# A change to a kernel

A Trainium2 kernel in Tile for eight cores. Each change is traced through the code before it is run; then its result is given, and at the end why.

## The inputs

From the reference program:

~~~python
D_MODEL = 1024
BATCH = 1
SEQ = 128
DEPTH = 1
DEC_BATCH = 1
DEC_SEQ = 256
PAST_LEN = 128
GRID_W = 64
FOURIER_WIDTH = D_MODEL
N_FOURIER_GROUPS = 8
FOURIER_GROUP_DIM = FOURIER_WIDTH // N_FOURIER_GROUPS
N_RET_HEADS = D_MODEL // 256
RET_HEAD_DIM = 128
RET_WIDTH = N_RET_HEADS * RET_HEAD_DIM
CHUNK = 128
IN_WIDTH = FOURIER_WIDTH + 4 * RET_WIDTH + 2 * D_MODEL
N_EXPERTS = 64
N_EXPERT_GROUPS = 8
TOPK_GROUPS = 4
TOP_K = 8
EXPERT_DIM = 256
SHARED_DIM = 256
ROUTED_SCALE = 2.5
ROPE_BASE = 10000.0
EPS = 1e-6
kernel_name = 'hybrid_fnet_retention_moe_diffusion_step'
_drawn_inputs = setup_float32
def setup_float32(seed: int = 0) -> dict:
    key = jax.random.key(0)
    ks = jax.random.split(key, 32)
    f32 = jnp.float32
    n = lambda i, shape, s: jax.random.normal(ks[i], shape, f32) * s
    gam = 1.0 - 2.0 ** (-5.0 - jnp.arange(N_RET_HEADS, dtype=f32))
    decay0 = jnp.log(gam) - jnp.log1p(-gam)
    st_shape = (DEC_BATCH, DEPTH, N_RET_HEADS, RET_HEAD_DIM, RET_HEAD_DIM)
    return {
        'x_prompt': n(0, (BATCH, SEQ, D_MODEL), 1.0),
        'x_sample': n(1, (DEC_BATCH, DEC_SEQ, D_MODEL), 1.0),
        'state_ret_fwd': n(2, st_shape, 0.5),
        'state_ret_bwd': n(3, st_shape, 0.5),
        'c': n(4, (DEC_BATCH, D_MODEL), 1.0),
        'c_ctx': n(5, (D_MODEL,), 1.0),
        'w_ada': n(6, (DEPTH, D_MODEL, 6 * D_MODEL), 0.5 * D_MODEL ** -0.5),
        'b_ada': n(7, (DEPTH, 6 * D_MODEL), 0.02),
        'norm1_g': 1.0 + n(8, (DEPTH, D_MODEL), 0.01),
        'norm2_g': 1.0 + n(9, (DEPTH, D_MODEL), 0.01),
        'w_in': n(10, (DEPTH, D_MODEL, IN_WIDTH), D_MODEL ** -0.5),
        'ret_decay_fwd': decay0[None] + n(11, (DEPTH, N_RET_HEADS), 0.01),
        'ret_decay_bwd': decay0[None] + n(12, (DEPTH, N_RET_HEADS), 0.01),
        'ret_gn_g': 1.0 + n(13, (DEPTH, RET_WIDTH), 0.01),
        'w_four_out': n(14, (DEPTH, FOURIER_WIDTH, D_MODEL), FOURIER_WIDTH ** -0.5),
        'w_ret_out': n(15, (DEPTH, RET_WIDTH, D_MODEL), RET_WIDTH ** -0.5),
        'w_out': n(16, (DEPTH, D_MODEL, D_MODEL), D_MODEL ** -0.5),
        'w_router': n(17, (DEPTH, D_MODEL, N_EXPERTS), D_MODEL ** -0.5),
        'router_bias': n(18, (DEPTH, N_EXPERTS), 0.01),
        'w_exp_gate': n(19, (DEPTH, N_EXPERTS, D_MODEL, EXPERT_DIM), D_MODEL ** -0.5),
        'w_exp_up': n(20, (DEPTH, N_EXPERTS, D_MODEL, EXPERT_DIM), D_MODEL ** -0.5),
        'w_exp_down': n(21, (DEPTH, N_EXPERTS, EXPERT_DIM, D_MODEL), EXPERT_DIM ** -0.5),
        'w_shared_gate': n(22, (DEPTH, D_MODEL, SHARED_DIM), D_MODEL ** -0.5),
        'w_shared_up': n(23, (DEPTH, D_MODEL, SHARED_DIM), D_MODEL ** -0.5),
        'w_shared_down': n(24, (DEPTH, SHARED_DIM, D_MODEL), SHARED_DIM ** -0.5),
        'final_norm_g': 1.0 + n(25, (D_MODEL,), 0.01),
    }
def setup_float32(seed=0):
    import zlib
    import numpy as np
    out = dict(_drawn_inputs(seed))
    spreads = {}
    factors = {'state_ret_fwd': 5.785,
     'state_ret_bwd': 4.86,
     'norm1_g': 5.297,
     'norm2_g': 3.075,
     'ret_gn_g': 6.639,
     'final_norm_g': 5.604}
    for name, (base, spread) in spreads.items():
        noise = np.random.default_rng([zlib.crc32(name.encode()), seed]).standard_normal(out[name].shape)
        drawn = base * np.exp(spread * noise) if base else spread * noise
        out[name] = __import__('jax').numpy.asarray(drawn.astype(out[name].dtype))
    for name, factor in factors.items():
        out[name] = (out[name] * factor).astype(out[name].dtype)
    return out
def setup_inputs():
    return {k: jnp.asarray(v).astype(jnp.bfloat16) for k, v in setup_float32(0).items()}
~~~

## The kernel

This version passes the check below. Parts that the changes do not touch are left out, as marked.

~~~python
import numpy as np
import ml_dtypes
from concourse import mybir, bass
BF = mybir.dt.bfloat16
F32 = mybir.dt.float32
F32R = mybir.dt.float32r
AF = mybir.ActivationFunctionType
ALU = mybir.AluOpType
AX = mybir.AxisListType
PE8 = ("core_a", "core_b", "hbm")
PE4 = ("core_a", "core_b")
EPS = 1e-6
def input_shard_spec():
    return {
        "w_exp_gate": (None, PE8, None, None),
        "w_exp_up": (None, PE8, None, None),
        "w_exp_down": (None, PE8, None, None),
        "state_ret_fwd": (None, None, PE4, None, None),
        "state_ret_bwd": (None, None, PE4, None, None),
        "ret_decay_fwd": (None, PE4),
        "ret_decay_bwd": (None, PE4),
        "ret_gn_g": (None, PE4),
    }
def _bf(a):
    return np.ascontiguousarray(a.astype(np.float32).astype(ml_dtypes.bfloat16))
def _tables():
    nf = 32
    inv = 10000.0 ** (-np.arange(nf, dtype=np.float64) / nf)
    r = np.repeat(np.arange(4), 64).astype(np.float64)
    c = np.tile(np.arange(64), 4).astype(np.float64)
    ang = np.concatenate([r[:, None] * inv, r[:, None] * inv, c[:, None] * inv, c[:, None] * inv], -1)
    cosT, sinT = np.cos(ang).T, np.sin(ang).T
    rot = np.zeros((128, 128))
# ... lines 34 to 37 left out
    def dft(n):
        k = np.arange(n)
        a = 2 * np.pi * np.outer(k, k) / n
        return np.cos(a) / np.sqrt(n), np.sin(a) / np.sqrt(n)
    cd, sd = dft(128)
    c2, s2 = dft(256)
    ident = np.eye(128)
    center = np.eye(128) - 1.0 / 128
    t = np.concatenate([cd, sd, -sd, c2[0:128], -s2[0:128]], 1).astype(np.float32)
    hi = t.astype(ml_dtypes.bfloat16)
    lo = (t - hi.astype(np.float32)).astype(ml_dtypes.bfloat16)
    bf = np.ascontiguousarray(np.concatenate([_bf(ident), _bf(rot.T), _bf(center), hi, lo, _bf(np.triu(np.ones((128, 128))))], 1))
    f32 = np.ascontiguousarray(np.concatenate([cosT, sinT], 1).astype(np.float32))
    return bf, f32
def kernel(tc, ins, outs):
    nc = tc.nc
    G8 = [list(range(8))]
    V, S, T, P = nc.vector, nc.scalar, nc.tensor, nc.gpsimd
    pid = nc.partition_id()
# ... lines 57 to 61 left out
    es = ExitStack()
    sb = es.enter_context(tc.sbuf_pool(name="sb", bufs=1))
    es.enter_context(tc.manual_schedule(engines={mybir.EngineType.SP, mybir.EngineType.Pool}))
    es1 = ExitStack()
    p1 = es1.enter_context(tc.sbuf_pool(name="p1", bufs=1))
    EARLY = set("""idi zz cf win hTh hTl hfull0 hfull1 junk2 ei emx emn darg DT uh ul vec vec2 fh fl fsb s0 sgc
        qh kh ql kl rope_a0 rope_a1 rope_b0 rope_b1 qf kf vh vl sg gsg pTf pTh pTl crs of oh ol osq orr qw ktw ktwl iq rsB""".split())
    def tile(shape, dt, name):
        return (p1 if name in EARLY else sb).tile(shape, dt, name=name)
    vec = tile([73, 128], BF, "vec")
    vec2 = tile([16, 128], BF, "vec2")
    nc.scalar.dma_start(out=vec2[0:8, :], in_=ins["c"][0].rearrange("(a b) -> a b", b=128))
    nc.scalar.dma_start(out=vec2[8:16, :], in_=ins["c_ctx"].rearrange("(a b) -> a b", b=128))
    x_sb = p1.tile([128, 3, 1024], BF, name="x_sb", tag="x_sb")
    wada = ins["w_ada"][0].rearrange("(k p) n -> p k n", p=128)
    wa1 = sb.tile([128, 8, 256], BF, name="wa1", tag="wsd")
    nc.sync.dma_start(out=x_sb[:, 0, :], in_=ins["x_sample"][0][0:128, :])
    nc.sync.dma_start(out=wa1[:], in_=wada[:, :, bass.ds(pid * 256, 256)])
    nc.scalar.dma_start(out=x_sb[:, 1, :], in_=ins["x_sample"][0][128:256, :])
    nc.sync.dma_start(out=x_sb[:, 2, :], in_=ins["x_prompt"][0])
    cb = tile([128, bft.shape[1]], BF, "cb")
    idi = tile([128, 128], F32, "idi")
    P.iota(idi[:], [[1, 128]], base=0, channel_multiplier=-1, allow_small_or_imprecise_dtypes=True)
    ident_t = tile([128, 128], BF, "ident")
    V.tensor_scalar(ident_t[:], idi[:], 0.0, None, ALU.is_equal)
    ident = ident_t[:]
    m1a = tile([128, 8, 4], F32, "m1a")
    rx = tile([128, 8, 200], F32, "rx")
    blk = tc.collective(replica_groups=G8, shared_outs=[m1a[:], rx[:]], sems=2)
    cc = blk.__enter__()
    zt = tile([128, 128], BF, "zt")
    V.memset(zt[:], 0.0)
    zz = tile([128, 512], BF, "zz")
    V.memset(zz[:], 0.0)
    P.dma_start(out=vec[0:48, :], in_=ins["b_ada"][0].rearrange("(a b) -> a b", b=128))
    P.dma_start(out=vec[48:56, :], in_=ins["norm1_g"][0].rearrange("(a b) -> a b", b=128))
    P.dma_start(out=vec[72:73, :], in_=ins["ret_gn_g"][:, :])
    P.dma_start(out=vec[56:64, :], in_=ins["norm2_g"][0].rearrange("(a b) -> a b", b=128))
    P.dma_start(out=vec[64:72, :], in_=ins["final_norm_g"].rearrange("(a b) -> a b", b=128))
    win = tile([128, 8, 896], BF, "win")
    wi = ins["w_in"][0].rearrange("(k p) n -> p k n", p=128)
    def load_qkvg(j):
        nc.sync.dma_start(out=win[:, :, j * 128:(j + 1) * 128], in_=wi[:, :, bass.ds(1024 + 512 * j + hid_ * 128, 128)])
    dec = tile([128, 2], BF, "dec")
    P.dma_start(out=dec[:, 0:1], in_=ins["ret_decay_fwd"][:, :].broadcast_to([128, 1]))
    P.dma_start(out=dec[:, 1:2], in_=ins["ret_decay_bwd"][:, :].broadcast_to([128, 1]))
    cf = tile([128, f32t.shape[1]], F32, "cf")
    s0 = tile([128, 2, 128], BF, "s0")
    xo = tile([48, 1024], BF, "xo")
    wa2 = sb.tile([128, 8, 512], BF, name="wa2", tag="wsg")
# ... lines 112 to 115 left out
    rbias = tile([48, 64], BF, "rbias")
    nc.sync.dma_start(out=win[:, :, 512:640], in_=wi[:, :, bass.ds(pid * 128, 128)])
    def load_mid():
        load_qkvg(0)
        load_qkvg(1)
        nc.sync.dma_start(out=cb[:, 128:], in_=bft_d[:, 128:])
        load_qkvg(2)
        load_qkvg(3)
        nc.sync.dma_start(out=cf[:], in_=f32_d[:, :])
        nc.sync.dma_start(out=s0[:, 0, :], in_=ins["state_ret_fwd"][0, 0, 0])
        nc.sync.dma_start(out=s0[:, 1, :], in_=ins["state_ret_bwd"][0, 0, 0])
        nc.sync.dma_start(out=win[:, :, 640:896], in_=wi[:, :, bass.ds(3072 + pid * 256, 256)])
        nc.sync.dma_start(out=wa2[:], in_=wada[:, :, bass.ds(2048 + pid * 512, 512)])
        nc.sync.dma_start(out=xo[0:32, :], in_=ins["x_sample"][0][bass.ds(pid * 32, 32), :])
        nc.sync.dma_start(out=xo[32:48, :], in_=ins["x_prompt"][0][bass.ds(pid * 16, 16), :])
        nc.sync.dma_start(out=wfo[:], in_=ins["w_four_out"][0].rearrange("(k p) n -> p k n", p=128))
        nc.sync.dma_start(out=wro[:], in_=ins["w_ret_out"][0].rearrange("(k p) n -> p k n", p=128))
        nc.sync.dma_start(out=wout[:], in_=ins["w_out"][0].rearrange("(k p) n -> p k n", p=128))
        nc.sync.dma_start(out=wrt[:], in_=ins["w_router"][0].rearrange("(k p) n -> p k n", p=128))
        nc.sync.dma_start(out=rbias[:], in_=ins["router_bias"][:, :].broadcast_to([48, 64]))
    weg, wed = [], []
    def alloc_experts(pool, es_):
        for e in es_:
            weg.append(pool.tile([128, 8, 512], BF, name=f"weg{e}"))
            wed.append(pool.tile([128, 2, 1024], BF, name=f"wed{e}"))
    def load_expert(e):
        g, d = weg[e], wed[e]
        nc.sync.dma_start(out=g[:, :, 0:256], in_=ins["w_exp_gate"][0, e].rearrange("(k p) n -> p k n", p=128))
        nc.sync.dma_start(out=g[:, :, 256:512], in_=ins["w_exp_up"][0, e].rearrange("(k p) n -> p k n", p=128))
        nc.sync.dma_start(out=d[:], in_=ins["w_exp_down"][0, e].rearrange("(k p) n -> p k n", p=128))
    def hold(e):
        for t_ in (weg[e][0:1, 0, 0:1], weg[e][0:1, 0, 256:257], wed[e][0:1, 0, 0:1]):
            P.memset(t_, 0.0)
    NPRE = 2
    alloc_experts(sb, range(NPRE))
    o = 0
    def nxt(n):
        nonlocal o
        r = cb[:, o:o + n]
        o += n
        return r
    _, rotT, center = [nxt(128) for _ in range(3)]
    TB = []
    for _ in range(2):
        cdsd, msd, c2a, ms2a = nxt(256), nxt(128), nxt(256), nxt(256)
        TB.append(dict(cdsd=cdsd, cd=cdsd[:, 0:128], msd=msd, ce=c2a[:, 0:256:2], co=c2a[:, 1:256:2], se=ms2a[:, 0:256:2], so=ms2a[:, 1:256:2]))
    tri = nxt(128)
    cosT, sinT = cf[:, 0:256], cf[:, 256:512]
    def const(val, dt, name):
        t = tile([128, 128], dt, name)
        V.memset(t[:].bitcast(F32) if dt == F32R else t[:], val)
        return t
    onesf = const(1.0, F32, "onesf")
    def split(hi, lo, src):
        S.copy(hi, src)
        V.tensor_tensor(lo, src, hi, ALU.subtract)
    mhalf = sb.tile([128, 3], F32, name="mhalf")
    P.memset(mhalf[:], -0.5)
    def diag_bcast(out, rs, n, w):
        for t in range(n):
            dg = diagt[0:w, t, 0:w]
            V.tensor_scalar(dg, ident[0:w, 0:w], rs[:, t:t + 1], None, ALU.mult)
            T.matmul(out[:, t * w:(t + 1) * w], onesf[0:w, :], dg, start=True, stop=True)
    diagt = sb.tile([128, 3, 128], F32, name="diagt")
    onec = sb.tile([128, 2], F32R, name="onec")
    V.memset(onec[:].bitcast(F32), 1.0)
    with tc.psum_pool(name="ps1", bufs=1) as ps:
        def pt(shape, dt, tag, bufs):
            return ps.tile(shape, dt, name=tag, tag=tag, bufs=bufs)
        def mod_mm(wt, nt, name, tag):
            mp = pt([128, nt, 2, 2], F32, tag, 1)
            for j in range(nt):
                for k in range(8):
                    T.matmul(mp[:, j], wt[:, k, j * 128:(j + 1) * 128], scTk[:, k], start=(k == 0), stop=(k == 7))
            mlo = tile([128, nt, 2], F32, name + "lo")
            V.tensor_copy(mlo[:], mp[:, :, 1])
            m = tile([128, nt * 2], F32, name)
            V.tensor_tensor(m[:].rearrange("p (t c) -> p t c", c=2), mp[:, :, 0], mlo[:], ALU.add)
            return m
        vT = tile([128, 96], F32, "vT")
# ... lines 196 to 202 left out
        junk3 = p1.tile([128, 1024], BF, name="junk3")
        xT = p1.tile([128, 8, 384], BF, name="xT")
        def xtrans(t):
            xp = pt([128, 8, 128], BF, ("b0", "b1", "b2")[t], 1)
            for d in range(8):
                T.transpose(xp[:, d, :], x_sb[:, t, d * 128:(d + 1) * 128], ident)
            return lambda: S.copy(xT[:, :, t * 128:(t + 1) * 128], xp[:])
        with tc.manual_schedule(engines={mybir.EngineType.PE, mybir.EngineType.DVE, mybir.EngineType.Activation}):
            warm = pt([128, 512], F32, "a0", 1)
            def heat(n, rhs):
                for i in range(n):
                    T.matmul(warm[:, 0:rhs.shape[-1]], zz[:, 0:128], rhs, start=True, stop=True)
# ... lines 215 to 230 left out
            P.memset(win[0:1, 0, 0:1], 0.0)
            cc.wait_inc(cc.sems[0], inc, acquire=[m1a[:]])
            load_mid()
            V.scalar_tensor_tensor(junk2[:, 0:512], x_sb[:, 2, 0:512], 1.0, x_sb[:, 2, 0:512], ALU.mult, ALU.mult, accum_out=ss[:, 2:3])
# ... lines 235 to 254 left out
            def xnorm(d):
                xns[d] = p1.tile([128, 384], F32, name="xn", bufs=3)
                V.tensor_tensor(xns[d][:], xT[:, d, :], rsB[:], ALU.mult)
# ... lines 258 to 262 left out
            for d in range(8):
                hf = p1.tile([128, 384], F32, name="hf", bufs=3)
# ... lines 265 to 270 left out
            dx = sb.tile([128, 2], F32, name="dx")
            V.tensor_copy(dx[:], dec[:])
            dab = sb.tile([128, 2], F32, name="dab")
# ... lines 274 to 277 left out
            lg = sb.tile([128, 2], F32, name="lg")
# ... lines 279 to 289 left out
            DT = tile([128, 512], F32, "DT")
# ... lines 291 to 302 left out
        pay = p1.tile([128, 8, 200], F32, name="pay", tag="x_sb")
        lateb = p1.tile([128, 12, 512], BF, name="lateb")
        def late(a, n, dt):
            v = lateb[:, a:a + n, :].rearrange("p a b -> p (a b)")
            return (v.bitcast(F32) if dt == F32 else v).rearrange("p (t c) -> p t c", t=3)
        def shard(ap384, item, fn):
            fn(pay[:, :, item * 48:item * 48 + 32], ap384[:, 0:256].rearrange("p (s j) -> p s j", s=8))
            fn(pay[:, :, item * 48 + 32:item * 48 + 48], ap384[:, 256:384].rearrange("p (s j) -> p s j", s=8))
        def bank(tag, shape=(128, 384), dt=F32):
            return ps.tile(list(shape), dt, name=tag, tag=tag)
        def proj_step(pp, col, d):
            for h in range(2):
                T.matmul(pp[:], win[:, d, col:col + 128], hT[h][:, d, :], start=(d == 0 and h == 0), stop=(d == 7 and h == 1))
        def mm3(out, lhs, rhs, start=True, stop=True):
            T.matmul(out, lhs[0], rhs[0], start=start, stop=False)
            T.matmul(out, lhs[0], rhs[1], start=False, stop=False)
            T.matmul(out, lhs[1], rhs[0], start=False, stop=stop)
        def tb(n):
            return (TB[0][n], TB[1][n])
        def sl(hl, *ix):
            return (hl[0][ix], hl[1][ix])
        A_ = slice(None)
        with tc.manual_schedule(engines={mybir.EngineType.PE}):
# ... lines 326 to 406 left out
            of = tile([128, 384], F32, "of")
# ... lines 408 to 458 left out
        inc = cc.remote_dma_broadcast_einops(rx[:], pay[:], remote_sem=cc.sems[1], rearrange="R p S f -> S p R f")
# ... lines 460 to 464 left out
        hold(1)
        cc.wait_inc(cc.sems[1], inc, acquire=[rx[:]])
        blk.__exit__(None, None, None)
        nc.sync.dma_start(out=wsg[:, :, 0:256], in_=ins["w_shared_gate"][0].rearrange("(k p) n -> p k n", p=128))
# ... lines 469 to 472 left out
        es1.close()
        p3 = es.enter_context(tc.sbuf_pool(name="p3", bufs=1, reuse_waits="tile"))
        alloc_experts(p3, range(NPRE, 8))
        SHARE = dict(ya="hg", ra="wsg", hgm="wfo", yta="wout", ST="rx", wrx="wro", rps="xoT", yx="wsd", x2="mg", x2q="mg2", x1q="mg2", u="mg", rr="h2T", ub="fx", y="hp", h2f="g1e", yT="h2T", sh_o="sh2e")
        def tile(shape, dt, name):
            if name in SHARE:
                pool = sb if SHARE[name] in ("wfo", "wout", "wsg", "wsd", "wro", "rx") else p3
                return pool.tile(shape, dt, name=name, tag=SHARE[name])
            return p3.tile(shape, dt, name=name)
# ... lines 482 to 484 left out
        blk = tc.collective(replica_groups=G8, shared_outs=[hg[:], cwg[:], sta[:]], sems=3)
        cc = blk.__enter__()
        P2E = {mybir.EngineType.PE, mybir.EngineType.DVE, mybir.EngineType.Activation}
# ... lines 488 to 494 left out
        HF = [slice(0, 4), slice(4, 8)]
# ... lines 496 to 506 left out
        V.tensor_scalar(modT[:, 16:24, :], modT[:, 16:24, :], 0.5, None, ALU.mult)
        def expand(name, src, g=None):
            t = tile([128, 8, 48], F32, name)
            for c, (a, b) in enumerate(((0, 32), (32, 48))):
                s_ = src[:, :, c:c + 1].broadcast_to([128, 8, b - a])
                if g is None:
                    P.tensor_copy(t[:, :, a:b], s_)
                else:
                    V.scalar_tensor_tensor(t[:, :, a:b], s_, 1.0, g.unsqueeze(2).broadcast_to([128, 8, b - a]), ALU.add, ALU.mult)
            return t
        g1e = expand("g1e", modT[:, 16:24, :])
        sh2e = expand("sh2e", modT[:, 24:32, :])
        A2e = expand("A2e", modT[:, 32:40, :], g=vT[:, 56:64])
        g2e = expand("g2e", modT[:, 40:48, :])
        for d in range(8):
            for h in range(2):
# ... lines 523 to 529 left out
        def ri(a):
            return a.rearrange("p (r i) j -> p r i j", i=2)
        mg = tile([128, 8, 48], F32, "mg")
        mg2 = tile([128, 8, 48], F32, "mg2")
        mgb = tile([128, 2, 8, 48], BF, "mgb")
        V.scalar_tensor_tensor(ri(mg2[:]), gv[:, 4:8], 1.0, ri(ro[:]), ALU.add, ALU.mult)
        for h in range(2):
            V.scalar_tensor_tensor(ri(mg[:, HF[h]]), gv[:, 2 * h:2 * h + 2], 1.0, ri(fos[h][:]), ALU.add, ALU.mult)
            V.tensor_tensor(mg[:, HF[h]], mg[:, HF[h]], mg2[:, HF[h]], ALU.add)
            split(mgb[:, 0, HF[h]], mgb[:, 1, HF[h]], mg[:, HF[h]])
        for h in range(2):
            for k in range(4):
# ... lines 542 to 559 left out
        for h in range(2):
            V.tensor_tensor(x1[:, HF[h]], mxs[h][:], g1e[:, HF[h]], ALU.mult)
            V.tensor_tensor(x1[:, HF[h]], x1[:, HF[h]], xoT[:, HF[h]], ALU.add)
            S.activation(x1q[:, HF[h]], x1[:, HF[h]], AF.Square)
            V.tensor_tensor(u[:, HF[h]], x1[:, HF[h]], A2e[:, HF[h]], ALU.mult)
            S.copy(ub[:, 0, HF[h]], u[:, HF[h]])
        for h in range(2):
            V.tensor_tensor(ub[:, 1, HF[h]], u[:, HF[h]], ub[:, 0, HF[h]], ALU.subtract)
        S.copy(srb[:], srp[:])
        wrx = tile([128, 4, 1024], BF, "wrx")
        sh2t = wrx[0:48, 3, :]
        vp = pt([48, 2], F32, "b0", 1)
        lgp = pt([48, 64], F32, "a1", 1)
# ... lines 573 to 577 left out
        for d in range(8):
            T.transpose(htp[:, d * 128:(d + 1) * 128], shb[:, 0, d, :], ident)
        for d in range(4, 8):
            T.matmul(vp[:], x1q[:, d, :], onec[:], start=False, stop=(d == 7))
        for h, d in [(0, d) for d in range(4, 8)] + [(1, d) for d in range(8)]:
            T.matmul(lgp[:], ub[:, h, d, :], wrt[:, d, :], start=False, stop=(h == 1 and d == 7))
        S.copy(sh2t[:, 0:512], htp[:, 0:512])
        utp = pt([48, 1024], BF, "a3", 1)
        for d in range(8):
            T.transpose(utp[:, d * 128:(d + 1) * 128], ub[:, 0, d, :], ident)
        r2 = sb.tile([48, 1], F32, name="r2")
        V.tensor_scalar(r2[:], vp[:, 0:1], 1.0 / 1024, EPS, ALU.mult, ALU.add)
        P.tensor_tensor(r2[:], r2[:], mhalf[0:48, 0:1], ALU.pow)
        V.tensor_copy(sh2t[:, 512:1024], htp[:, 512:1024])
        rp = pt([128, 48], F32, "a0", 1)
        sc = tile([48, 64], F32, "sc")
        V.scalar_tensor_tensor(sc[:], lgp[:], r2[:, 0:1], srb[:], ALU.mult, ALU.add)
        diag_bcast(rp, r2, 1, 48)
        S.activation(sc[:], sc[:], AF.Tanh, scale=0.5)
        hp = tile([48, 1024], BF, "hp")
        for a in (0, 512):
            S.activation(hp[:, a:a + 512], utp[:, a:a + 512], AF.Copy, scale=r2[:, 0:1])
            P.tensor_tensor(hp[:, a:a + 512], hp[:, a:a + 512], sh2t[:, a:a + 512], ALU.add)
        tok = "R (b j) f -> S (R j) b f"
        inc_h = cc.remote_dma_broadcast_einops(hg[:], hp[:], remote_sem=cc.sems[0], repeat=tok, sizes=dict(b=3, j=16))
        rps = tile([128, 8, 48], F32, "rps")[:, 0, :]
        S.copy(rps, rp[:])
        h2f = tile([128, 8, 48], F32, "h2f")
        h2T = tile([128, 8, 48], BF, "h2T")
        V.tensor_scalar(sc[:], sc[:], 0.5, 0.5, ALU.mult, ALU.add)
        bi = tile([48, 64], F32, "bi")
        V.tensor_tensor(bi[:], sc[:], rbias[:], ALU.add)
        m8 = tile([48, 8, 8], F32, "m8")
        for g in range(8):
            V.max(m8[:, g, :], bi[:, g * 8:(g + 1) * 8])
        gs = tile([48, 8], F32, "gs")
        V.tensor_tensor(gs[:], m8[:, :, 0], m8[:, :, 1], ALU.add)
        gm8 = tile([48, 8], F32, "gm8")
        V.max(gm8[:], gs[:])
        V.tensor_scalar(gs[:], gs[:], gm8[:, 3:4], -1e30, ALU.is_lt, ALU.mult)
        V.tensor_tensor(bi[:].rearrange("p (g e) -> p g e", g=8), bi[:].rearrange("p (g e) -> p g e", g=8), gs[:].unsqueeze(2).broadcast_to([48, 8, 8]), ALU.add)
        t8 = tile([48, 8], F32, "t8")
        V.max(t8[:], bi[:])
# ... lines 621 to 625 left out
        V.tensor_scalar(hpc[:], cw[:], cs[:], 2.5, ALU.mult, ALU.mult)
        inc_c = cc.remote_dma_broadcast_einops(cwg[:], hpc[:], remote_sem=cc.sems[1], repeat=tok, sizes=dict(b=3, j=16))
        P.tensor_tensor(h2f[:], u[:], rps.unsqueeze(1).broadcast_to([128, 8, 48]), ALU.mult)
        P.tensor_tensor(h2T[:], h2f[:], sh2e[:], ALU.add)
        cc.wait_inc(cc.sems[0], inc_h, acquire=[hg[:]])
        for e in range(2, 8):
            hold(e)
        cc.wait_inc(cc.sems[1], inc_c, acquire=[cwg[:]])
        for e in range(2, 8):
            load_expert(e)
        inc_s = cc.remote_dma_broadcast_einops(sta[:], st[:], remote_sem=cc.sems[2], repeat="R p f -> S p R f")
        cc.wait_inc(cc.sems[2], inc_s, acquire=[sta[:]])
        blk.__exit__(None, None, None)
        for j in range(2):
            nc.sync.dma_start(out=outs[2 + j][0, 0].rearrange("h p e -> p h e"), in_=sta[:, 0:8:2, j * 128:(j + 1) * 128])
        p2s.__exit__(None, None, None)
    C = 80
    C2 = 32
    NS = 8 * C
    NB = NS // 128
# ... lines 646 to 653 left out
    yta = tile([128, 8192], BF, "yta")
    mo = hgm[:, 5120:8192].rearrange("p (h s d j) -> p h s d j", h=2, s=8, d=4)
    accA = yta[:, 5120:8192].rearrange("p (d t) -> p d t", d=8)
    ysb = [wrx[:, i] for i in range(4)]
    ST = tile([128, NB, 384], BF, "ST")
    Smx = tile([128, 3 * NS], BF, "Smx")
# ... lines 660 to 665 left out
    with tc.psum_pool(name="ps3", bufs=1) as ps, tc.manual_schedule(engines={mybir.EngineType.PE, mybir.EngineType.DVE, mybir.EngineType.Activation}):
        def pt(shape, dt, tag, bufs):
            return ps.tile(shape, dt, name=tag, tag=tag, bufs=bufs)
        V.tensor_copy(ownb[:], cwg[:, :, bass.ds(V.partition_id() * 8, 8)])
        V.tensor_scalar(msk[:], ownb[:], 0.0, None, ALU.is_gt)
        P.memset(yta[:, 5120:8192], 0.0)
        tot = pt([1, 8], F32, "sc", 2)
        for b in range(3):
            T.matmul(tot[:], onesb[:, 0:1], msk[:, b, :], start=(b == 0), stop=(b == 2))
        cum = pt([128, 3, 8], F32, "ga", 2)
        for b in range(3):
            for b2 in range(b):
                T.matmul(cum[:, b, :], onesb[:], msk[:, b2, :], start=(b2 == 0), stop=False)
            T.matmul(cum[:, b, :], tri, msk[:, b, :], start=(b == 0), stop=True)
        V.tensor_reduce(mxc[:], tot[:], AX.X, ALU.max)
        V.tensor_scalar(cnt[:], mxc[:], float(C2 - 1 - C), 0.0, ALU.add, ALU.max)
        V.tensor_tensor(pos[:], cum[:], msk[:], ALU.mult)
        V.tensor_copy(posb[:], pos[:])
        shp = pt([128, 4, 48], F32, "y0", 1)
        for f in range(4):
            for d in range(8):
                T.matmul(shp[:, f, :], wsg[:, d, f * 128:(f + 1) * 128], h2T[:, d, :], start=(d == 0), stop=(d == 7))
        shs = tile([128, 2, 48], F32, "shs")
        S.activation(shs[:], shp[:, 0:2, :], AF.Silu)
        shh = tile([128, 2, 48], BF, "shh")
        V.tensor_tensor(shh[:], shs[:], shp[:, 2:4, :], ALU.mult)
        sho = pt([128, 8, 48], F32, "y1", 1)
        def shared_down():
            for d in range(8):
                for f in range(2):
                    T.matmul(sho[:, d, :], wsd[:, f, d * 128:(d + 1) * 128], shh[:, f, :], start=(f == 0), stop=(f == 1))
        sh_o = tile([128, 8, 48], F32, "sh_o")
        def shared_out():
            V.tensor_tensor(sh_o[:], sho[:], g2e[:], ALU.mult)
            P.tensor_tensor(sh_o[:], sh_o[:], x1[:], ALU.add)
        def extra_round():
            NS2 = 8 * C2
            xg = hgm[:, 0:8 * NS2].rearrange("p (d c) -> p d c", d=8)
            Se = yta[:, 512:512 + 3 * NS2].rearrange("p (b s) -> p b s", b=3)
            We = yta[:, 1536:1536 + 3 * NS2].rearrange("p (b s) -> p b s", b=3)
            V.tensor_copy(posb[:], pos2[:])
            bc = [128, 3, 8, C2]
            Se4, We4 = [a.rearrange("p b (e c) -> p b e c", e=8) for a in (Se, We)]
            V.tensor_tensor(Se4, iotaC[:, 0:C2].unsqueeze(1).unsqueeze(1).broadcast_to(bc), posb[:].unsqueeze(3).broadcast_to(bc), ALU.is_equal)
            V.tensor_tensor(We4, Se4, ownb[:].unsqueeze(3).broadcast_to(bc), ALU.mult)
            for d in range(8):
                gp = pt([128, NS2], F32, "ga", 2)
                for b in range(3):
                    T.matmul(gp[:], hg[:, b, d * 128:(d + 1) * 128], Se[:, b, :], start=(b == 0), stop=(b == 2))
                S.copy(xg[:, d, :], gp[:])
            for k in range(2):
                tp = pt([128, 3, 128], BF, "sc", 2)
                for b in range(3):
                    T.transpose(tp[:, b, :], We[:, b, k * 128:(k + 1) * 128], ident)
                V.tensor_copy(ST[:, k, :], tp[:].rearrange("p b t -> p (b t)"))
            hxs = [yta[0:32, 3072 + 256 * i:3328 + 256 * i] for i in range(2)]
            hTs = [yta[:, 3584 + 2 * C2 * i:3584 + 2 * C2 * (i + 1)].rearrange("p (f c) -> p f c", f=2) for i in range(2)]
            def up(e):
                gu = pt([32, 512], F32, "gu", 2)
                for d in range(8):
                    T.matmul(gu[:], xg[:, d, e * C2:(e + 1) * C2], weg[e][:, d, :], start=(d == 0), stop=(d == 7))
                hx = hxs[e % 2]
                S.activation(hx, gu[:, 0:256], AF.Silu)
                V.tensor_tensor(hx, hx, gu[:, 256:512], ALU.mult)
            def dn(e):
                hx, hT_ = hxs[e % 2], hTs[e % 2]
                tp = pt([128, 2, C2], BF, "sc", 2)
                for f in range(2):
                    T.transpose(tp[:, f, :], hx[:, f * 128:(f + 1) * 128], ident[0:32, 0:32])
                V.tensor_copy(hT_, tp[:])
                for q in range(2):
                    yq = pt([32, 512], F32, f"y{q}", 1)
                    for f in range(2):
                        T.matmul(yq[:], hT_[:, f, :], wed[e][:, f, q * 512:(q + 1) * 512], start=(f == 0), stop=(f == 1))
                    (S.copy, V.tensor_copy)[q](ysb[e // 4][(e % 4) * 32:(e % 4 + 1) * 32, q * 512:(q + 1) * 512], yq[:])
            up(0)
            for e in range(8):
                if e < 7:
                    up(e + 1)
                dn(e)
            for d in range(8):
                sp = pt([128, 384], F32, "ga", 2)
                for k in range(2):
                    T.matmul(sp[:], ysb[k][:, d * 128:(d + 1) * 128], ST[:, k, :], start=(k == 0), stop=(k == 1))
                V.tensor_tensor(accA[:, d, :], sp[:], accA[:, d, :], ALU.add)
        more = nc.values_load(cnt[0:1, 0:1], min_val=0, max_val=384) // C2
        with tc.If(more > 0):
            V.tensor_scalar(pos2[:], pos[:], float(C), None, ALU.subtract)
            with tc.For_i(0, more):
                extra_round()
                V.tensor_scalar(pos2[:], pos2[:], float(C2), None, ALU.subtract)
            V.tensor_copy(posb[:], pos[:])
        shared_down()
        yx = tile([128, 2, 1024], BF, "yx")
        ysb.append(yx[:, 0])
        ra = tile([128, 2, 8, 192], BF, "ra")
        ya = tile([128, 3, 1024], BF, "ya")
        blk = tc.collective(replica_groups=G8, shared_outs=[ra[:], ya[:]], sems=3)
        cc = blk.__enter__()
        def moe_round():
            NS = 8 * C
            NB = NS // 128
            hgat = hgm[:, 0:8 * NS].rearrange("p (d c) -> p d c", d=8)
            ytr = yta[:, 0:8 * NS].rearrange("p (d c) -> p d c", d=8)
            Sf = Smx[:, 0:3 * NS].rearrange("p (b s) -> p b s", b=3)
            Sw = Swx[:, 0:3 * NS].rearrange("p (b s) -> p b s", b=3)
            def gather(e0, e1):
                n = (e1 - e0) * C
                def one(d):
                    gp = pt([128, 4 * C], F32, "ga", 2)
                    for b in range(3):
                        T.matmul(gp[:, 0:n], hg[:, b, d * 128:(d + 1) * 128], Sf[:, b, e0 * C:e1 * C], start=(b == 0), stop=(b == 2))
                    S.copy(hgat[:, d, e0 * C:e1 * C], gp[:, 0:n])
                return [lambda d=d: one(d) for d in range(8)]
            def weighted(e0, e1):
                V.tensor_tensor(Sw_[:, :, e0:e1], Sm[:, :, e0:e1], spread(ownb[:], e0, e1), ALU.mult)
            def transpose_sel(k):
                tp = pt([128, 3, 128], BF, "sc", 2)
                for b in range(3):
                    T.transpose(tp[:, b, :], Sw[:, b, k * 128:(k + 1) * 128], ident)
                V.tensor_copy(ST[:, k, :], tp[:].rearrange("p b t -> p (b t)"))
            hids = {}
            def gate_up(e):
                gu = []
                def one(m):
                    if m == 0:
                        gu.append(pt([128, 4, C], F32, "gu", 2))
                    g_ = gu[0]
                    for d in range(8):
                        T.matmul(g_[:, m, :], weg[e][:, d, m * 128:(m + 1) * 128], hgat[:, d, e * C:(e + 1) * C], start=(d == 0), stop=(d == 7))
                    if m == 3:
                        s1 = p3.tile([128, 2, C], BF, name="s1", bufs=2)
                        S.activation(s1[:], g_[:, 0:2, :], AF.Silu)
                        hid = p3.tile([128, 2, C], BF, name="hid", bufs=2)
                        V.tensor_tensor(hid[:], s1[:], g_[:, 2:4, :], ALU.mult)
                        hids[e] = hid
                return [lambda m=m: one(m) for m in range(4)]
            def down(e):
                def one(q):
                    yp = pt([128, 4, C], F32, f"y{q}", 1)
                    for dd in range(4):
                        d = q * 4 + dd
                        for f in range(2):
                            T.matmul(yp[:, dd, :], wed[e][:, f, d * 128:(d + 1) * 128], hids[e][:, f, :], start=(f == 0), stop=(f == 1))
                    (S.copy, V.tensor_copy)[q](ytr[:, q * 4:q * 4 + 4, e * C:(e + 1) * C], yp[:])
                return [lambda q=q: one(q) for q in range(2)]
            def slots(k):
                tp = pt([128, 1024], BF, "sc", 2)
                for d in range(8):
                    T.transpose(tp[:, d * 128:(d + 1) * 128], ytr[:, d, k * 128:(k + 1) * 128], ident)
                S.copy(ysb[k][:, 0:512], tp[:, 0:512])
                V.tensor_copy(ysb[k][:, 512:1024], tp[:, 512:1024])
            def sc_mm(sp, ks, d, start, stop):
                for k in ks:
                    T.matmul(sp[:], ysb[k][:, d * 128:(d + 1) * 128], ST[:, k, :], start=(start and k == ks[0]), stop=(stop and k == ks[-1]))
            def view(a):
                return a.rearrange("p (b s j) -> p b s j", b=3, s=8)
            def mod_(d):
                return mo[:, d // 4, :, d % 4, :].rearrange("p s (b j) -> p b s j", b=3)
            def scatter_first(ks):
                def one(d):
                    sp = pt([128, 384], F32, "ga", 2)
                    sc_mm(sp, ks, d, True, True)
                    V.tensor_tensor(accA[:, d, :], sp[:], accA[:, d, :], ALU.add)
                return [lambda d=d: one(d) for d in range(8)]
            def run(*lists):
                n = max(len(l) for l in lists)
                done = [0] * len(lists)
                for i in range(n):
                    for x, l in enumerate(lists):
                        while done[x] < len(l) * (i + 1) // n:
                            l[done[x]]()
                            done[x] += 1
            ts = [lambda k=k: transpose_sel(k) for k in range(NB)]
            sl_ = [lambda k=k: slots(k) for k in range(NB)]
            run(gather(0, 4))
            shared_out()
            weighted(0, 4)
            weighted(4, 8)
            run(gate_up(0) + gate_up(1), gather(4, 8))
            run(down(0))
            run(gate_up(2), ts[0:2])
            run(down(1))
            run(gate_up(3), [ts[2], sl_[0]])
            run(down(2))
            run(gate_up(4), ts[3:5])
            run(down(3))
            run(gate_up(5), [sl_[1]])
            run(down(4))
            sl_[2]()
            run(gate_up(6) + down(5) + gate_up(7) + down(6), scatter_first([0, 1, 2]))
            sl_[3]()
            run(down(7))
            sps = {}
            def open_(d):
                sps[d] = pt([128, 384], F32, ("ga", "ga", "gu", "gu")[d % 4], 2)
                sc_mm(sps[d], [3], d, True, False)
            for d in range(4):
                open_(d)
            sl_[4]()
            for d in range(8):
                if d >= 4:
                    open_(d)
                sc_mm(sps[d], [4], d, False, True)
                if d in (1, 5):
                    tm = hgm[:, d * 384:(d + 1) * 384]
                    S.copy(tm, sps[d][:])
                    P.tensor_tensor(mod_(d), view(tm), view(accA[:, d, :]), ALU.add)
                else:
                    V.tensor_tensor(mod_(d), view(sps[d][:]), view(accA[:, d, :]), ALU.add)
        Sm = Smx[:].rearrange("p (b e c) -> p b e c", b=3, e=8)
        Sw_ = Swx[:].rearrange("p (b e c) -> p b e c", b=3, e=8)
        def spread(a, e0, e1):
            return a[:, :, e0:e1].unsqueeze(3).broadcast_to([128, 3, e1 - e0, C])
        for e0 in (0, 4):
            V.tensor_tensor(Sm[:, :, e0:e0 + 4], iotaC[:].unsqueeze(1).unsqueeze(1).broadcast_to([128, 3, 4, C]), spread(posb[:], e0, e0 + 4), ALU.is_equal)
        moe_round()
    with tc.psum_pool(name="ps4", bufs=1) as ps:
        incs = [cc.remote_dma_broadcast_einops(ra[:, h], mo[:, h].rearrange("p s d j -> p s (d j)"), remote_sem=cc.sems[h], rearrange="R p S f -> S p R f") for h in range(2)]
        x2 = tile([128, 8, 48], F32, "x2")
        x2q = tile([128, 8, 48], F32R, "x2q")
        yT = tile([128, 8, 48], BF, "yT")
        vp = ps.tile([48, 2], F32, name="vp")
        yps = [ps.tile([48, 512], BF, name=f"yp{h}") for h in range(2)]
        hot = ps.tile([128, 384], F32, name="hot")
        for i in range(8):
            T.matmul(hot[:], ident, ST[:, 0, :], start=True, stop=True)
        for h in range(2):
            cc.wait_inc(cc.sems[h], incs[h], acquire=[ra[:, h]])
            rp = ps.tile([128, 192], F32, name=f"rp{h}")
            for r in range(8):
                T.matmul(rp[:], ident, ra[:, h, r, :], start=(r == 0), stop=(r == 7))
            dd = slice(h * 4, h * 4 + 4)
            V.tensor_tensor(x2[:, dd], rp[:].rearrange("p (d j) -> p d j", d=4), g2e[:, dd], ALU.mult)
            V.tensor_tensor(x2[:, dd], x2[:, dd], sh_o[:, dd], ALU.add)
            S.activation(x2q[:, dd], x2[:, dd], AF.Square)
            for d in range(h * 4, h * 4 + 4):
                T.matmul(vp[:], x2q[:, d, :], onec[:], start=(d == 0), stop=(d == 7))
        for h in range(2):
            dd = slice(h * 4, h * 4 + 4)
            V.tensor_tensor(yT[:, dd], x2[:, dd], vT[:, 64 + 4 * h:68 + 4 * h].unsqueeze(2).broadcast_to([128, 4, 48]), ALU.mult)
            for d in range(h * 4, h * 4 + 4):
                T.transpose(yps[h][:, d % 4 * 128:(d % 4 + 1) * 128], yT[:, d, :], ident)
        r3 = sb.tile([48, 1], F32, name="r3")
        V.tensor_scalar(r3[:], vp[:, 0:1], 1.0 / 1024, EPS, ALU.mult, ALU.add)
        P.tensor_tensor(r3[:], r3[:], mhalf[0:48, 0:1], ALU.pow)
        y = tile([48, 1024], BF, "y")
        S.activation(y[:, 0:512], yps[0][:], AF.Copy, scale=r3[:, 0:1])
        V.tensor_scalar(y[:, 512:1024], yps[1][:], r3[:, 0:1], None, ALU.mult)
        inc = cc.remote_dma_broadcast_einops(ya[:], y[:], remote_sem=cc.sems[2], repeat=tok, sizes=dict(b=3, j=16))
        cc.wait_inc(cc.sems[2], inc, acquire=[ya[:]])
        blk.__exit__(None, None, None)
    o1 = outs[1][0].rearrange("(s b j) d -> b s j d", s=8, b=2)
    nc.sync.dma_start(out=o1[0], in_=ya[:, 0])
    nc.scalar.dma_start(out=o1[1], in_=ya[:, 1])
    nc.sync.dma_start(out=outs[0][0], in_=ya[:, 2])
    es.close()
~~~

## The check

Each version is built for the chip and then run in the instruction-level simulator with its race detector on. The run must end, and the outputs must be finite and agree with the reference within bounds. A version can fail by a data race, a semaphore race, a deadlock, NaN or inf, wrong values, a read of memory that it has not written, or a refusal by the build. The simulator fills memory that was never written with NaN and refuses most reads of bytes that still belong to an earlier tile. Tile gives a tile its slot at its first write; tiles of one tag take their slots in the order in which the code first writes them, while other ready work may be reordered; a deadlock over slots is found when the kernel is built.

## Change 1, to the kernel above

~~~diff
--- before.py
+++ after.py
@@ -78,7 +78,7 @@
     nc.sync.dma_start(out=x_sb[:, 0, :], in_=ins["x_sample"][0][0:128, :])
     nc.sync.dma_start(out=wa1[:], in_=wada[:, :, bass.ds(pid * 256, 256)])
     nc.scalar.dma_start(out=x_sb[:, 1, :], in_=ins["x_sample"][0][128:256, :])
-    nc.sync.dma_start(out=x_sb[:, 2, :], in_=ins["x_prompt"][0])
+    nc.scalar.dma_start(out=x_sb[:, 2, :], in_=ins["x_prompt"][0])
     cb = tile([128, bft.shape[1]], BF, "cb")
     idi = tile([128, 128], F32, "idi")
     P.iota(idi[:], [[1, 128]], base=0, channel_multiplier=-1, allow_small_or_imprecise_dtypes=True)
@@ -595,9 +595,9 @@
         diag_bcast(rp, r2, 1, 48)
         S.activation(sc[:], sc[:], AF.Tanh, scale=0.5)
         hp = tile([48, 1024], BF, "hp")
-        for a in (0, 512):
-            S.activation(hp[:, a:a + 512], utp[:, a:a + 512], AF.Copy, scale=r2[:, 0:1])
-            P.tensor_tensor(hp[:, a:a + 512], hp[:, a:a + 512], sh2t[:, a:a + 512], ALU.add)
+        V.scalar_tensor_tensor(hp[:, 0:512], utp[:, 0:512], r2[:, 0:1], sh2t[:, 0:512], ALU.mult, ALU.add)
+        S.activation(hp[:, 512:1024], utp[:, 512:1024], AF.Copy, scale=r2[:, 0:1])
+        P.tensor_tensor(hp[:, 512:1024], hp[:, 512:1024], sh2t[:, 512:1024], ALU.add)
         tok = "R (b j) f -> S (R j) b f"
         inc_h = cc.remote_dma_broadcast_einops(hg[:], hp[:], remote_sem=cc.sems[0], repeat=tok, sizes=dict(b=3, j=16))
         rps = tile([128, 8, 48], F32, "rps")[:, 0, :]
@@ -688,7 +688,6 @@
         shs = tile([128, 2, 48], F32, "shs")
         S.activation(shs[:], shp[:, 0:2, :], AF.Silu)
         shh = tile([128, 2, 48], BF, "shh")
-        V.tensor_tensor(shh[:], shs[:], shp[:, 2:4, :], ALU.mult)
         sho = pt([128, 8, 48], F32, "y1", 1)
         def shared_down():
             for d in range(8):
@@ -755,13 +754,17 @@
                 extra_round()
                 V.tensor_scalar(pos2[:], pos2[:], float(C2), None, ALU.subtract)
             V.tensor_copy(posb[:], pos[:])
-        shared_down()
-        yx = tile([128, 2, 1024], BF, "yx")
-        ysb.append(yx[:, 0])
-        ra = tile([128, 2, 8, 192], BF, "ra")
-        ya = tile([128, 3, 1024], BF, "ya")
-        blk = tc.collective(replica_groups=G8, shared_outs=[ra[:], ya[:]], sems=3)
-        cc = blk.__enter__()
+        b3 = {}
+        def open_block():
+            yx = tile([128, 2, 1024], BF, "yx")
+            ysb.append(yx[:, 0])
+            b3["ra"] = tile([128, 2, 8, 192], BF, "ra")
+            b3["ya"] = tile([128, 2, 3, 512], BF, "ya")
+            b3["blk"] = tc.collective(replica_groups=G8, shared_outs=[b3["ra"][:], b3["ya"][:]], sems=4)
+            b3["cc"] = b3["blk"].__enter__()
+        def send(h):
+            return b3["cc"].remote_dma_broadcast_einops(b3["ra"][:, h], mo[:, h].rearrange("p s d j -> p s (d j)"), remote_sem=b3["cc"].sems[h], rearrange="R p S f -> S p R f")
+        incs = []
         def moe_round():
             NS = 8 * C
             NB = NS // 128
@@ -839,9 +842,11 @@
             ts = [lambda k=k: transpose_sel(k) for k in range(NB)]
             sl_ = [lambda k=k: slots(k) for k in range(NB)]
             run(gather(0, 4))
+            shared_down()
             shared_out()
             weighted(0, 4)
             weighted(4, 8)
+            open_block()
             run(gate_up(0) + gate_up(1), gather(4, 8))
             run(down(0))
             run(gate_up(2), ts[0:2])
@@ -873,50 +878,55 @@
                     P.tensor_tensor(mod_(d), view(tm), view(accA[:, d, :]), ALU.add)
                 else:
                     V.tensor_tensor(mod_(d), view(sps[d][:]), view(accA[:, d, :]), ALU.add)
+                if d % 4 == 3:
+                    incs.append(send(d // 4))
         Sm = Smx[:].rearrange("p (b e c) -> p b e c", b=3, e=8)
         Sw_ = Swx[:].rearrange("p (b e c) -> p b e c", b=3, e=8)
         def spread(a, e0, e1):
             return a[:, :, e0:e1].unsqueeze(3).broadcast_to([128, 3, e1 - e0, C])
         for e0 in (0, 4):
+            if e0:
+                V.tensor_tensor(shh[:], shs[:], shp[:, 2:4, :], ALU.mult)
             V.tensor_tensor(Sm[:, :, e0:e0 + 4], iotaC[:].unsqueeze(1).unsqueeze(1).broadcast_to([128, 3, 4, C]), spread(posb[:], e0, e0 + 4), ALU.is_equal)
         moe_round()
-    with tc.psum_pool(name="ps4", bufs=1) as ps:
-        incs = [cc.remote_dma_broadcast_einops(ra[:, h], mo[:, h].rearrange("p s d j -> p s (d j)"), remote_sem=cc.sems[h], rearrange="R p S f -> S p R f") for h in range(2)]
+    cc, ra, ya = b3["cc"], b3["ra"], b3["ya"]
+    with tc.psum_pool(name="ps4", bufs=1) as ps, tc.manual_schedule(engines=P2E):
         x2 = tile([128, 8, 48], F32, "x2")
         x2q = tile([128, 8, 48], F32R, "x2q")
         yT = tile([128, 8, 48], BF, "yT")
         vp = ps.tile([48, 2], F32, name="vp")
         yps = [ps.tile([48, 512], BF, name=f"yp{h}") for h in range(2)]
         hot = ps.tile([128, 384], F32, name="hot")
-        for i in range(8):
+        for i in range(5):
             T.matmul(hot[:], ident, ST[:, 0, :], start=True, stop=True)
         for h in range(2):
             cc.wait_inc(cc.sems[h], incs[h], acquire=[ra[:, h]])
             rp = ps.tile([128, 192], F32, name=f"rp{h}")
             for r in range(8):
                 T.matmul(rp[:], ident, ra[:, h, r, :], start=(r == 0), stop=(r == 7))
-            dd = slice(h * 4, h * 4 + 4)
-            V.tensor_tensor(x2[:, dd], rp[:].rearrange("p (d j) -> p d j", d=4), g2e[:, dd], ALU.mult)
-            V.tensor_tensor(x2[:, dd], x2[:, dd], sh_o[:, dd], ALU.add)
-            S.activation(x2q[:, dd], x2[:, dd], AF.Square)
+            V.tensor_tensor(x2[:, HF[h]], rp[:].rearrange("p (d j) -> p d j", d=4), g2e[:, HF[h]], ALU.mult)
+            V.tensor_tensor(x2[:, HF[h]], x2[:, HF[h]], sh_o[:, HF[h]], ALU.add)
+            S.activation(x2q[:, HF[h]], x2[:, HF[h]], AF.Square)
+        for h in range(2):
+            V.tensor_tensor(yT[:, HF[h]], x2[:, HF[h]], vT[:, 64 + 4 * h:68 + 4 * h].unsqueeze(2).broadcast_to([128, 4, 48]), ALU.mult)
             for d in range(h * 4, h * 4 + 4):
                 T.matmul(vp[:], x2q[:, d, :], onec[:], start=(d == 0), stop=(d == 7))
-        for h in range(2):
-            dd = slice(h * 4, h * 4 + 4)
-            V.tensor_tensor(yT[:, dd], x2[:, dd], vT[:, 64 + 4 * h:68 + 4 * h].unsqueeze(2).broadcast_to([128, 4, 48]), ALU.mult)
-            for d in range(h * 4, h * 4 + 4):
-                T.transpose(yps[h][:, d % 4 * 128:(d % 4 + 1) * 128], yT[:, d, :], ident)
+        for d in range(8):
+            T.transpose(yps[d // 4][:, d % 4 * 128:(d % 4 + 1) * 128], yT[:, d, :], ident)
         r3 = sb.tile([48, 1], F32, name="r3")
         V.tensor_scalar(r3[:], vp[:, 0:1], 1.0 / 1024, EPS, ALU.mult, ALU.add)
         P.tensor_tensor(r3[:], r3[:], mhalf[0:48, 0:1], ALU.pow)
         y = tile([48, 1024], BF, "y")
-        S.activation(y[:, 0:512], yps[0][:], AF.Copy, scale=r3[:, 0:1])
-        V.tensor_scalar(y[:, 512:1024], yps[1][:], r3[:, 0:1], None, ALU.mult)
-        inc = cc.remote_dma_broadcast_einops(ya[:], y[:], remote_sem=cc.sems[2], repeat=tok, sizes=dict(b=3, j=16))
-        cc.wait_inc(cc.sems[2], inc, acquire=[ya[:]])
-        blk.__exit__(None, None, None)
+        V.tensor_scalar(y[:, 0:512], yps[0][:], r3[:, 0:1], None, ALU.mult)
+        S.activation(y[:, 512:1024], yps[1][:], AF.Copy, scale=r3[:, 0:1])
+        inc = [cc.remote_dma_broadcast_einops(ya[:, h], y[:, h * 512:(h + 1) * 512], remote_sem=cc.sems[2 + h], repeat=tok, sizes=dict(b=3, j=16)) for h in range(2)]
+        for h in range(2):
+            cc.wait_inc(cc.sems[2 + h], inc[h], acquire=[ya[:, h]])
+        b3["blk"].__exit__(None, None, None)
     o1 = outs[1][0].rearrange("(s b j) d -> b s j d", s=8, b=2)
-    nc.sync.dma_start(out=o1[0], in_=ya[:, 0])
-    nc.scalar.dma_start(out=o1[1], in_=ya[:, 1])
-    nc.sync.dma_start(out=outs[0][0], in_=ya[:, 2])
+    for h in range(2):
+        hs = slice(h * 512, h * 512 + 512)
+        nc.sync.dma_start(out=o1[0][:, :, hs], in_=ya[:, h, 0])
+        nc.scalar.dma_start(out=o1[1][:, :, hs], in_=ya[:, h, 1])
+        (nc.sync, nc.scalar)[h].dma_start(out=outs[0][0][:, hs], in_=ya[:, h, 2])
     es.close()
~~~

### Trace

1. Hunks in order.
 - a) The load of `x_sb[:, 2, :]` moves from the sync queue to the scalar queue.
 - b) `hp[:, 0:512]` is now one Vector `scalar_tensor_tensor` from PSUM `utp`. The upper half stays on Scalar and Pool.
 - c) The multiply that fills `shh` from `shs` and `shp[:, 2:4, :]` (PSUM tag "y0", bufs 1) leaves its place before `shared_down`.
 - d) `shared_down()` leaves its place after the If. `yx` (tag "wsd"), `ra` ("wsg"), `ya` ("hg") and the collective go into `open_block`, with sems 3 -> 4 and `ya` reshaped to `[128, 2, 3, 512]`. `send` is new, and `incs` moves here from the tail.
 - e) `moe_round` now calls `shared_down()` after `gather(0, 4)`, and `open_block()` before `gather(4, 8)`.
 - f) `send(d // 4)` runs after d = 3 and d = 7.
 - g) The `shh` multiply reappears in the `Sm` loop under `if e0:`.
 - h) The tail: manual schedule, `vp` matmuls after both halves, transposes in one loop, swapped engines for `y`, two final broadcasts on sems 2 and 3, and output DMAs by column half.

2. Hunk a. The bytes of `x_sb[:, 2, :]` are the same 1024 columns and only the issuing engine differs. Readers such as `V.scalar_tensor_tensor(junk2[:, 0:512], x_sb[:, 2, 0:512], ...)` depend on the tile, and Tile generates the semaphore. Closed.

3. Hunk b. Are the operands legal? `utp` is the only PSUM tensor input. `r2[:, 0:1]` is a [48, 1] pointer scalar in SBUF, `sh2t` is SBUF, and all start at partition 0. The Trainium skill's PSUM page allows Vector one PSUM tensor input of any dtype, so bf16 `utp` is readable. `sh2t[:, 0:512]` is written by `S.copy(sh2t[:, 0:512], htp[:, 0:512])` earlier, and `r2` by the Pool `pow`. The arithmetic `utp*r2 + sh2t` is the same sum with one rounding fewer. The Scalar and Vector reads of `utp` touch one bank, and Tile serializes same-bank accesses of two engines within a tensor. Closed.

4. Hunks c and g. Does the later `shh` multiply still find `shp` in its bank? The order of uses of tag "y0" in pool ps3 must be listed.
 - `shp = pt([128, 4, 48], F32, "y0", 1)`, first written by the 32 shared matmuls, f = 0..3 and d = 0..7.
 - `S.activation(shs[:], shp[:, 0:2, :], AF.Silu)` reads it.
 - Then the traced code reaches `with tc.If(more > 0):` with `extra_round()` inside. This body is built whatever `more` is at run time.
 - In `dn(e)`, `yq = pt([32, 512], F32, f"y{q}", 1)`; at e = 0, q = 0 the tag is "y0", with one slot, and `T.matmul(yq[:], hT_[:, f, :], wed[e]...)` first writes it.
 - Only after the If, in the `Sm` loop's second trip (e0 = 4), comes `V.tensor_tensor(shh[:], shs[:], shp[:, 2:4, :], ALU.mult)`, the last reader of `shp`.

5. Can the slot be freed in time? `shp` is released only after all its accessors, the `shh` multiply among them. With bufs 1, the `yq` of e = 0, q = 0 cannot take the slot until then. That matmul is inside the If, which is scheduled as one discrete unit: instructions outside cannot be interleaved with those inside. The multiply also cannot move ahead, because the pool's body lists DVE and PE in `tc.manual_schedule(...)`, so Vector keeps the code's order: the If's Vector work, `V.tensor_copy(posb[:], pos[:])`, `Sm` for e0 = 0, then the multiply. PE keeps its order too, with `yq` ahead of everything after the If.

6. The cycle is therefore: `yq` in the If waits for the release of `shp`; that release waits for the `shh` multiply; the multiply stands behind the If. In the earlier version the multiply stood directly after the Silu, ahead of the If, so the release came first. Could e = 4 or a later loop trip matter? No; the very first `dn(0)` is already blocked, and q = 1 is not needed.

7. Does tag "y1" suffer likewise? `sho = pt(..., "y1", 1)` is called before the If, but its first write is in `shared_down`, now after `run(gather(0, 4))`. A slot is given at the first write, so the If's "y1" tiles come first and are finished. `shared_out()` reads `sho` before `down(0)` takes "y1". Closed. After the If, `down(0)` with q = 0 takes "y0" behind the multiply, which would be fine.

8. Hunk d and e names. `shared_down` needs `shh`, written in the `Sm` loop before `moe_round()`. `yx` takes "wsd" after `shared_down`'s last read of `wsd`, and `ra` takes "wsg" after the `shp` matmuls. `ya` is given tag "hg" in `open_block`, while `gather(4, 8)` is still to read `hg`. A peer can send `ya` only after receiving every core's `ra`, sent after the gathers. `ysb[4]` is appended before `slots(4)`. No fault there.

9. Hunk f. `mo[:, 0]` holds d = 0..3: d = 1 by Pool from `tm` and the others by Vector, all traced before `send(0)`. `mo[:, 1]` is complete at d = 7. `tm` for d = 5 occupies hgm columns 1920 to 2303, while `mo` starts at 5120, so nothing overlaps.

10. Hunk h. PSUM tiles: vp, yp0, yp1, hot, rp0, rp1, six banks of eight. The `vp` group starts at d = 0 and stops at d = 7, alone in its bank. PE order is rp0, rp1, vp, transposes; Vector order is x2 halves, then `yT`; no cycle. `HF[h]` equals the old `dd`. `ya[:, h]` is `[128, 3, 512]`, fed from 512 columns of `y`, with sems 2 and 3 of four. The output slices cover columns 0..511 and 512..1023. Closed.

11. Weighing: the one fault is the "y0" slot cycle of steps 4 to 6. It does not depend on timing or on the value of `more`, as it lies in the traced order, and slot deadlocks are found when the kernel is built. The forecast is a deadlock, reported while building.

Verdict before the run: it deadlocks (chance of passing: 4 in 100).

### Result

The version deadlocked.

~~~text
concourse.bass_interp.DeadlockException: Deadlock detected!
Tile y0_1557 (needed by I-1444, BassTileConditionalBlock from kernel.py::751) is waiting for a slot of tag 'y0' (without tag= or offset=, a tile's tag is its name) of pool 'ps3' (bufs=1); all of that tag's slots are held by y0_1392.
If the tiles on a line above must be live at the same time, raise bufs= for their tag or give some of them another tag.
Core 0, ins I-1749, InstTensorTensor from kernel.py::890 deadlocked waiting for instruction I-1748, InstTensorCopy from kernel.py::756 to complete in instruction I-1749
Core 0, ins I-1749, InstTensorTensor from kernel.py::890 deadlocked waiting for instruction I-1444, BassTileConditionalBlock from kernel.py::751 to start in instruction I-1749
Core 0, ins I-1750, InstTensorTensor from kernel.py::889 deadlocked waiting for instruction I-1749, InstTensorTensor from kernel.py::890 to start in instruction I-1750
Core 0, ins I-1751, InstTensorTensor from kernel.py::890 deadlocked waiting for instruction I-1748, InstTensorCopy from kernel.py::756 to complete in instruction I-1751
Core 0, ins I-1751, InstTensorTensor from kernel.py::890 deadlocked waiting for instruction I-1750, InstTensorTensor from kernel.py::889 to start in instruction I-1751
Core 0, ins I-1753, InstMatmult from kernel.py::780 deadlocked waiting for instruction I-1749, InstTensorTensor from kernel.py::890 to complete in instruction I-1753
Core 0, ins I-1753, InstMatmult from kernel.py::780 deadlocked waiting for instruction I-1744, InstMatmult from kernel.py::748 to start in instruction I-1753
Core 0, ins I-1753, InstMatmult from kernel.py::780 deadlocked waiting for instruction I-1444, BassTileConditionalBlock from kernel.py::751 to start in instruction I-1753
Core 0, ins I-1754, InstMatmult from kernel.py::780 deadlocked waiting for instruction I-1749, InstTensorTensor from kernel.py::890 to complete in instruction I-1754
Core 0, ins I-1754, InstMatmult from kernels/tile_own_c80a7d93
~~~

## Trying a fix

Steps 4 to 6 found it. `y0_1392` is `shp`, `y0_1557` is `yq`, and I-1444 is the If at line 751. I-1750, line 889, is the `shh` multiply, behind I-1749 and I-1748. It must run before the If, since all eight banks are taken.

~~~diff
--- before.py
+++ after.py
@@ -689,4 +689,5 @@
         S.activation(shs[:], shp[:, 0:2, :], AF.Silu)
         shh = tile([128, 2, 48], BF, "shh")
+        V.tensor_tensor(shh[:], shs[:], shp[:, 2:4, :], ALU.mult)
         sho = pt([128, 8, 48], F32, "y1", 1)
         def shared_down():
@@ -886,6 +887,4 @@
             return a[:, :, e0:e1].unsqueeze(3).broadcast_to([128, 3, e1 - e0, C])
         for e0 in (0, 4):
-            if e0:
-                V.tensor_tensor(shh[:], shs[:], shp[:, 2:4, :], ALU.mult)
             V.tensor_tensor(Sm[:, :, e0:e0 + 4], iotaC[:].unsqueeze(1).unsqueeze(1).broadcast_to([128, 3, 4, C]), spread(posb[:], e0, e0 + 4), ALU.is_equal)
         moe_round()
~~~

The last reader of `shp` again precedes the If, so `yq` can take "y0"; `shared_down` still finds `shh` written. No tile or bank is added. The remaining risk is a second fault hidden by the deadlock: the collective opened inside `moe_round`, `send(0)` ahead of the last adds, or the two final broadcasts into the reused "hg" slot. The trace's checks of these hold on a recount, so a pass is likely. Chance of passing: 85 in 100.

The patched version passed the check.

The run confirms that the early multiply breaks the cycle and that nothing hidden by it fails the check; the patched version was not run on a chip. It cures the fault for the check and gives up the multiply's place between the two `Sm` operations. "It must run before the If" is too strong: `yq` in `dn` could instead take a slot of "ga", whose tiles there are read before their slots are needed again.

## Why change 1 failed

Two rules of Tile decide the case, with Vector's manual order, which keeps the multiply behind the `If`: a tile's slot is released only after all its accessors, and an `If` is scheduled as one unit, so it cannot start while a tile first written inside it needs a slot of a tag whose slots are all held by tiles used again only after it. Before the change the multiply directly followed the Silu, so both readers of `shp` came ahead of the `If` in the manual orders of their engines, Scalar and Vector.

On a chip. The build stops while the instructions are being ordered, so no program exists and nothing reaches a chip.

The trace in hindsight. The forecast was right, and steps 4 to 6 decided it. Recounted: "y0" has one slot, `yq` asks for it at q = 0, the tags of ps3 fill all eight banks, and the tail's vp, yp0, yp1, hot, rp0 and rp1 make six. The pass of the patched version shows that the check accepts the moved sends and the split `ya` together; no run tested either alone. The patch leaves "y1" inside the `If`, so the pass also bears out step 7: `sho`, first written after the `If`, does not block it. Step 8's order between cores was not run alone, and the left-out lines were not traced.

To carry over. When the last use of a tile moves past an `If` or loop, check whether any tile first written inside that block, whether or not the branch is taken, needs a slot of the same tag while all of that tag's slots are held by tiles used again only after the block.
